# RWKV input projection moved to split-precision (high/low float32r) matmuls, sharing the FFN's split helpers

A Trainium2 kernel in raw Bass, reviewed for correctness before it was run.

## The reference

~~~python
import functools
import jax, jax.numpy as jnp
from jax import lax
import numpy as np
D_MODEL = 1024
BATCH = 1
SEQ = 1024
DEPTH = 1
DEC_BATCH = 8
DEC_SEQ = 1
PAST_LEN = 1024
PAGE_SIZE = 128
N_META = 16
D_RWKV = D_MODEL // 2
RWKV_HEAD = 64
H_RWKV = D_RWKV // RWKV_HEAD
LORA_DECAY = 64
LORA_A = 64
LORA_GATE = 128
D_FOX = D_MODEL // 2
FOX_HEAD = 64
H_FOX = D_FOX // FOX_HEAD
D_FF = 4 * D_MODEL
Q_BLOCK = 128
D_SHIFT = 3 * D_RWKV + LORA_DECAY + LORA_A + LORA_GATE
D_FOX_IN = 3 * D_FOX + H_FOX
D_GATES = 2 * D_MODEL
D_IN = D_SHIFT + D_FOX_IN + D_GATES
RMS_EPS = 1e-6
GN_EPS = 64e-5
kernel_name = 'rwkv7_fox_gated_hybrid_step'
def rms_norm(x, g):
    xf = x.astype(jnp.float32)
    y = xf * lax.rsqrt(jnp.mean(xf * xf, axis=-1, keepdims=True) + RMS_EPS)
    return (y * g.astype(jnp.float32)).astype(x.dtype)
def wkv_scan(r, decay, k, v, kk, a, state0):
    def step(state, inp):
        r_t, w_t, k_t, v_t, kk_t, a_t = inp
        s_kk = jnp.einsum('bhvk,bhk->bhv', state, kk_t)
        state = (state * w_t[:, :, None, :]
                 - s_kk[..., None] * (kk_t * a_t)[:, :, None, :]
                 + v_t[..., None] * k_t[:, :, None, :])
        return state, jnp.einsum('bhvk,bhk->bhv', state, r_t)
    xs = tuple(jnp.moveaxis(z, 1, 0) for z in (r, decay, k, v, kk, a))
    state, ys = lax.scan(step, state0, xs)
    return jnp.moveaxis(ys, 0, 1), state
def rwkv_time_mix(u_r, shift_prev, wkv0, lw):
    f32 = jnp.float32
    bsz, t = u_r.shape[:2]
    prev = jnp.concatenate([shift_prev[:, None, :].astype(u_r.dtype), u_r[:, :-1]], axis=1)
    us = u_r + lw['mu_shift'] * (prev - u_r)
    cuts = [D_RWKV, 2 * D_RWKV, 3 * D_RWKV, 3 * D_RWKV + LORA_DECAY, 3 * D_RWKV + LORA_DECAY + LORA_A]
    r, k, v, zw, za, zg = jnp.split(us, cuts, axis=-1)
    w_raw = -jax.nn.softplus(-(lw['w0'] + jnp.tanh(zw) @ lw['w_decay_up']).astype(f32)) - 0.5
    decay = jnp.exp(-jnp.exp(w_raw))
    a = jax.nn.sigmoid((lw['a0'] + za @ lw['w_a_up']).astype(f32))
    g = (jax.nn.sigmoid(zg) @ lw['w_g_up']).astype(f32)
    heads = lambda z: z.astype(f32).reshape(bsz, t, H_RWKV, RWKV_HEAD)
    r, k, v, decay, a = heads(r), heads(k), heads(v), heads(decay), heads(a)
    k_k = lw['k_k'].astype(f32).reshape(H_RWKV, RWKV_HEAD)
    k_a = lw['k_a'].astype(f32).reshape(H_RWKV, RWKV_HEAD)
    kk = k * k_k
    kk = kk / jnp.maximum(jnp.sqrt(jnp.sum(kk * kk, axis=-1, keepdims=True)), 1e-12)
    k = k * (1.0 + (a - 1.0) * k_a)
    y, wkv = wkv_scan(r, decay, k, v, kk, a, wkv0.astype(f32))
    mu = jnp.mean(y, axis=-1, keepdims=True)
    var = jnp.mean(jnp.square(y - mu), axis=-1, keepdims=True)
    y = ((y - mu) * lax.rsqrt(var + GN_EPS)).reshape(bsz, t, D_RWKV)
    y = y * lw['ln_x_w'].astype(f32) + lw['ln_x_b'].astype(f32)
    bonus = jnp.sum(r * k * lw['r_k'].astype(f32), axis=-1, keepdims=True) * v
    out = (y + bonus.reshape(bsz, t, D_RWKV)) * g
    return out.astype(u_r.dtype), u_r[:, -1], wkv.astype(wkv0.dtype)
def _fox_block(q, cq, pq, k, v, ck, pk):
    s = jnp.einsum('bhqd,bhkd->bhqk', q, k).astype(jnp.float32) * (FOX_HEAD ** -0.5)
    s = s + cq[..., :, None] - ck[..., None, :]
    s = jnp.where(pk[None, :] <= pq[:, None], s, -jnp.inf)
    p = jax.nn.softmax(s, axis=-1)
    return jnp.einsum('bhqk,bhkd->bhqd', p.astype(v.dtype), v)
def fox_attention(q, cq, pq, k, v, ck, pk):
    bsz, nh, nq, dh = q.shape
    if nq <= Q_BLOCK:
        return _fox_block(q, cq, pq, k, v, ck, pk)
    nb = -(-nq // Q_BLOCK)
    pad = nb * Q_BLOCK - nq
    qb = jnp.pad(q, ((0, 0), (0, 0), (0, pad), (0, 0))).reshape(bsz, nh, nb, Q_BLOCK, dh).transpose(2, 0, 1, 3, 4)
    cqb = jnp.pad(cq, ((0, 0), (0, 0), (0, pad))).reshape(bsz, nh, nb, Q_BLOCK).transpose(2, 0, 1, 3)
    pqb = jnp.pad(pq, (0, pad)).reshape(nb, Q_BLOCK)
    out = lax.map(lambda blk: _fox_block(blk[0], blk[1], blk[2], k, v, ck, pk), (qb, cqb, pqb))
    out = out.transpose(1, 2, 0, 3, 4).reshape(bsz, nh, nb * Q_BLOCK, dh)
    return out[:, :, :nq]
def attend_prompt(q, k, v, lf):
    bsz, t = q.shape[:2]
    pos = jnp.arange(t, dtype=jnp.int32)
    c = jnp.cumsum(lf, axis=1).transpose(0, 2, 1)
    qh, kh, vh = q.transpose(0, 2, 1, 3), k.transpose(0, 2, 1, 3), v.transpose(0, 2, 1, 3)
    m = N_META
    o_meta = fox_attention(qh[:, :, :m], c[:, :, :m], pos[:m], kh[:, :, :m], vh[:, :, :m], c[:, :, :m], pos[:m])
    o_real = fox_attention(qh[:, :, m:], c[:, :, m:], pos[m:], kh, vh, c, pos)
    o = jnp.concatenate([o_meta, o_real], axis=2)
    return o.transpose(0, 2, 1, 3).reshape(bsz, t, D_FOX)
def attend_sample(k_pool, v_pool, lf_pool, page_table, q, k, v, lf):
    nb, n_pages = page_table.shape
    past = n_pages * k_pool.shape[1]
    t = q.shape[1]
    k_past = k_pool[page_table].reshape(nb, past, H_FOX, FOX_HEAD)
    v_past = v_pool[page_table].reshape(nb, past, H_FOX, FOX_HEAD)
    lf_past = lf_pool[page_table].reshape(nb, past, H_FOX).astype(jnp.float32)
    k_all = jnp.concatenate([k_past, k.astype(k_past.dtype)], axis=1).transpose(0, 2, 1, 3)
    v_all = jnp.concatenate([v_past, v.astype(v_past.dtype)], axis=1).transpose(0, 2, 1, 3)
    c = jnp.cumsum(jnp.concatenate([lf_past, lf], axis=1), axis=1).transpose(0, 2, 1)
    pos = jnp.arange(past + t, dtype=jnp.int32)
    o = fox_attention(q.transpose(0, 2, 1, 3).astype(k_all.dtype), c[:, :, past:], pos[past:], k_all, v_all, c, pos)
    return o.transpose(0, 2, 1, 3).reshape(nb, t, D_FOX).astype(q.dtype)
def decoder_layer(x, shift_prev, wkv0, attend, lw):
    bsz, t = x.shape[:2]
    h = rms_norm(x, lw['norm_mix'])
    u = h @ lw['w_in']
    u_r, u_f, u_g = jnp.split(u, [D_SHIFT, D_SHIFT + D_FOX_IN], axis=-1)
    o_r, new_shift, new_wkv = rwkv_time_mix(u_r, shift_prev, wkv0, lw)
    q, k, v, f_logit = jnp.split(u_f, [D_FOX, 2 * D_FOX, 3 * D_FOX], axis=-1)
    q = q.reshape(bsz, t, H_FOX, FOX_HEAD)
    k = k.reshape(bsz, t, H_FOX, FOX_HEAD)
    v = v.reshape(bsz, t, H_FOX, FOX_HEAD)
    lf = jax.nn.log_sigmoid((f_logit + lw['b_forget']).astype(jnp.float32))
    o_f = attend(q, k, v, lf)
    g_r, g_f = jnp.split(u_g, 2, axis=-1)
    merged = jax.nn.sigmoid(g_r) * (o_r @ lw['w_br_rwkv']) + jax.nn.sigmoid(g_f) * (o_f @ lw['w_br_fox'])
    x = x + merged @ lw['w_out']
    h2 = rms_norm(x, lw['norm_ffn'])
    x = x + jnp.square(jax.nn.relu(h2 @ lw['w_ffn_up'])) @ lw['w_ffn_down']
    return x, (new_shift, new_wkv, k, v, lf.astype(x.dtype))
def setup_inputs(seed: int = 0) -> dict:
    key = jax.random.key(seed)
    ks = jax.random.split(key, 32)
    f32 = jnp.float32
    nrm = lambda kk, shape, s: s * jax.random.normal(kk, shape, f32)
    n_pages = PAST_LEN // PAGE_SIZE
    n_used = DEC_BATCH * n_pages
    n_pool = n_used + max(1, n_used // 4)
    perm = jax.random.permutation(ks[0], n_pool)
    page_table = perm[:n_used].reshape(DEC_BATCH, n_pages).astype(jnp.int32)
    L = DEPTH
    return {
        'x_prompt': nrm(ks[1], (BATCH, SEQ, D_MODEL), 1.0),
        'x_sample': nrm(ks[2], (DEC_BATCH, DEC_SEQ, D_MODEL), 1.0),
        'state_shift': nrm(ks[3], (L, DEC_BATCH, D_SHIFT), 1.0),
        'state_wkv': nrm(ks[4], (L, DEC_BATCH, H_RWKV, RWKV_HEAD, RWKV_HEAD), 0.3),
        'cache_k': nrm(ks[5], (L, n_pool, PAGE_SIZE, H_FOX, FOX_HEAD), 1.0),
        'cache_v': nrm(ks[6], (L, n_pool, PAGE_SIZE, H_FOX, FOX_HEAD), 1.0),
        'cache_logf': jax.nn.log_sigmoid(3.0 + nrm(ks[7], (L, n_pool, PAGE_SIZE, H_FOX), 1.0)),
        'page_table': page_table,
        'meta_tokens': nrm(ks[8], (N_META, D_MODEL), 1.0),
        'norm_mix': 1.0 + nrm(ks[9], (L, D_MODEL), 0.02),
        'w_in': nrm(ks[10], (L, D_MODEL, D_IN), D_MODEL ** -0.5),
        'mu_shift': jax.random.uniform(ks[11], (L, D_SHIFT), f32),
        'w0': -2.0 + nrm(ks[12], (L, D_RWKV), 0.5),
        'w_decay_up': nrm(ks[13], (L, LORA_DECAY, D_RWKV), LORA_DECAY ** -0.5),
        'a0': nrm(ks[14], (L, D_RWKV), 0.1),
        'w_a_up': nrm(ks[15], (L, LORA_A, D_RWKV), LORA_A ** -0.5),
        'w_g_up': nrm(ks[16], (L, LORA_GATE, D_RWKV), LORA_GATE ** -0.5),
        'k_k': 0.85 + nrm(ks[17], (L, D_RWKV), 0.05),
        'k_a': 1.0 + nrm(ks[18], (L, D_RWKV), 0.05),
        'r_k': nrm(ks[19], (L, H_RWKV, RWKV_HEAD), 0.1),
        'ln_x_w': 1.0 + nrm(ks[20], (L, D_RWKV), 0.02),
        'ln_x_b': nrm(ks[21], (L, D_RWKV), 0.02),
        'b_forget': jax.random.uniform(ks[22], (L, H_FOX), f32, 1.0, 5.0),
        'w_br_rwkv': nrm(ks[23], (L, D_RWKV, D_MODEL), D_RWKV ** -0.5),
        'w_br_fox': nrm(ks[24], (L, D_FOX, D_MODEL), D_FOX ** -0.5),
        'w_out': nrm(ks[25], (L, D_MODEL, D_MODEL), D_MODEL ** -0.5),
        'norm_ffn': 1.0 + nrm(ks[26], (L, D_MODEL), 0.02),
        'w_ffn_up': nrm(ks[27], (L, D_MODEL, D_FF), D_MODEL ** -0.5),
        'w_ffn_down': nrm(ks[28], (L, D_FF, D_MODEL), D_FF ** -0.5),
        'norm_final': 1.0 + nrm(ks[29], (D_MODEL,), 0.02),
    }
def reference(x_prompt, x_sample, state_shift, state_wkv, cache_k, cache_v, cache_logf, page_table,
              meta_tokens, norm_mix, w_in, mu_shift, w0, w_decay_up, a0, w_a_up, w_g_up, k_k, k_a, r_k,
              ln_x_w, ln_x_b, b_forget, w_br_rwkv, w_br_fox, w_out, norm_ffn, w_ffn_up, w_ffn_down,
              norm_final):
    bsz = x_prompt.shape[0]
    meta = jnp.broadcast_to(meta_tokens[None].astype(x_prompt.dtype), (bsz, N_META, D_MODEL))
    xp = jnp.concatenate([meta, x_prompt], axis=1)
    xs = x_sample
    p_shift, p_wkv, p_k, p_v, p_lf = [], [], [], [], []
    s_shift, s_wkv, s_k, s_v, s_lf = [], [], [], [], []
    for l in range(DEPTH):
        lw = {
            'norm_mix': norm_mix[l], 'w_in': w_in[l], 'mu_shift': mu_shift[l], 'w0': w0[l],
            'w_decay_up': w_decay_up[l], 'a0': a0[l], 'w_a_up': w_a_up[l], 'w_g_up': w_g_up[l],
            'k_k': k_k[l], 'k_a': k_a[l], 'r_k': r_k[l], 'ln_x_w': ln_x_w[l], 'ln_x_b': ln_x_b[l],
            'b_forget': b_forget[l], 'w_br_rwkv': w_br_rwkv[l], 'w_br_fox': w_br_fox[l],
            'w_out': w_out[l], 'norm_ffn': norm_ffn[l], 'w_ffn_up': w_ffn_up[l],
            'w_ffn_down': w_ffn_down[l],
        }
        shift0 = jnp.zeros((bsz, D_SHIFT), xp.dtype)
        wkv0 = jnp.zeros((bsz, H_RWKV, RWKV_HEAD, RWKV_HEAD), xp.dtype)
        xp, (sh, wk, kr, vr, lr) = decoder_layer(xp, shift0, wkv0, attend_prompt, lw)
        p_shift.append(sh); p_wkv.append(wk); p_k.append(kr); p_v.append(vr); p_lf.append(lr)
        attend = functools.partial(attend_sample, cache_k[l], cache_v[l], cache_logf[l], page_table)
        xs, (sh, wk, kr, vr, lr) = decoder_layer(xs, state_shift[l], state_wkv[l], attend, lw)
        s_shift.append(sh); s_wkv.append(wk); s_k.append(kr); s_v.append(vr); s_lf.append(lr)
    y_prompt = rms_norm(xp[:, N_META:], norm_final)
    y_sample = rms_norm(xs, norm_final)
    return (y_prompt, y_sample,
            jnp.stack(p_shift), jnp.stack(p_wkv), jnp.stack(p_k), jnp.stack(p_v), jnp.stack(p_lf),
            jnp.stack(s_shift), jnp.stack(s_wkv), jnp.stack(s_k), jnp.stack(s_v), jnp.stack(s_lf))
_drawn_inputs = setup_inputs
def setup_inputs(seed=0):
    import zlib
    import numpy as np
    out = dict(_drawn_inputs(seed))
    spreads = {}
    factors = {'k_k': 25.417,
     'ln_x_w': 21.747,
     'ln_x_b': 22.068,
     'norm_ffn': 3.221,
     'norm_final': 24.936,
     'cache_logf': 24.239,
     'r_k': 4.428}
    for name, (base, spread) in spreads.items():
        noise = np.random.default_rng([zlib.crc32(name.encode()), seed]).standard_normal(out[name].shape)
        drawn = base * np.exp(spread * noise) if base else spread * noise
        out[name] = __import__('jax').numpy.asarray(drawn.astype(out[name].dtype))
    for name, factor in factors.items():
        out[name] = (out[name] * factor).astype(out[name].dtype)
    return out
~~~

## The kernel before

This version passed the check below.

Parts that the change does not touch are left out, as marked.

~~~python
from contextlib import ExitStack
import numpy as np
import concourse.bass as bass
from concourse import mybir
from concourse.alu_op_type import AluOpType as ALU
F32 = mybir.dt.float32
F32R = mybir.dt.float32r
I32 = mybir.dt.int32
ACT = mybir.ActivationFunctionType
AX = mybir.AxisListType
P = 128
D = 1024
KT = D // P
T_META, SEQ, DEC = 16, 1024, 8
TP = T_META + SEQ
TS = TP + DEC
TT = 1050
NG, G = 3, TT // 3
C = 104
NC = TP // C
HD = 64
NH = 8
HP = NH // 2
PAGE, NPG, POOL = 128, 8, 80
VW = NH * HD + NH
FF_CH = 4
RW_T = 14
SCALE = HD ** -0.5
E_HALF = 0.6065306597126334
C_ID, C_ONE, C_BLK, C_SUF = 0, 128, 256, 384
C_AM = 512
C_CM = C_AM + C
C_LV = C_CM + 2 * C
N_LV = 7
C_ALL = C_LV + N_LV * C
V_NM, V_NF, V_NL, V_MU, V_W0, V_A0, V_KK, V_KA, V_RK, V_LW, V_LB, V_EPS, V_GEPS, V_BF = (
    0, 8, 16, 24, 38, 42, 46, 50, 54, 58, 62, 66, 67, 68)
V_ALL = 70
PV_RW, PV_FOX, PV_GATE, PV_BR, PV_OUT, PV_FF = 7, 6, 8, 8, 4, 32
# ... lines 40 to 44 left out
PAIRS = V_FF0 + PV_FF
PV_FILL = PV_FOX + PV_GATE
C_FOX = PV_FOX
SB_COLS = 56904
class Order:
    def __init__(self, eng, sem):
        self.eng, self.sem, self.base, self.n = eng, sem, 0, 0
    def __call__(self, ins):
        self.n += 1
        ins.then_inc(self.sem, 1)
        self.eng.wait_ge(self.sem, self.base + self.n)
    def enter(self, i, per, first=0):
        self.outer, self.per = self.base + self.n, per
        self.base, self.n = i * per + (self.outer - first * per), 0
    def leave(self, count):
        assert self.n == self.per, ("steps in the loop's body", self.n, self.per)
        self.base, self.n = self.outer + count * self.per, 0
# ... lines 62 to 72 left out
def build(nc, A):
    with ExitStack() as ctx:
        def sem(name):
            return ctx.enter_context(nc.semaphore(name))
        ctx.enter_context(nc.sbuf_tensor("sb", [P, SB_COLS], F32))
        sb_at = nc.sbuf_base - 4 * SB_COLS
        PT_SB = ctx.enter_context(nc.sbuf_tensor("page_ids", [1, DEC * NPG], I32))
        PS = ctx.enter_context(nc.psum_tensor("ps", [P, 8, 512], F32))
        chunk_dram = nc.dram_tensor("chunk_dram", [P, NC, 6, HP, C], F32, kind="Internal").ap()
        bg_dram = nc.dram_tensor("bg_dram", [P, 2 * HP, TT], F32, kind="Internal").ap()
        gate_dram = nc.dram_tensor("gate_dram", [2 * KT, P, TT], F32, kind="Internal").ap()
        cneg_dram = nc.dram_tensor("cneg_dram", [NH, TP], F32, kind="Internal").ap()
        samp_dram = nc.dram_tensor("samp_dram", [6, DEC, NH * HD], F32, kind="Internal").ap()
        ysamp_dram = nc.dram_tensor("ysamp_dram", [DEC, NH, HD], F32, kind="Internal").ap()
        def own(name, at, *dims, dtype=F32):
            assert at + int(np.prod(dims)) <= SB_COLS
            return nc.alloc_sbuf_tensor_at(name, [P, *dims], dtype, offset=sb_at + 4 * at).ap()
        placed = 0
        def keep_tensor(name, *dims):
            nonlocal placed
            at, placed = placed, placed + -(-int(np.prod(dims)) // 8) * 8
            return own(name, at, *dims)
        cst = keep_tensor("constants", C_ALL)
        W = keep_tensor("weights", 2, D)
        wl = keep_tensor("lora_weights", 512)
        wg = keep_tensor("gate_weights", 512)
        wf = keep_tensor("forget_weights", KT, NH)
        par = keep_tensor("params", V_ALL)
        lfT = keep_tensor("log_forget", TT)
        ht_at = placed
        HT = keep_tensor("normed", KT, TT)
        FX = keep_tensor("fox", 12, TT)
        ar = placed
        arena = own("arena", ar, SB_COLS - ar)
        def view(at, *dims):
            n = int(np.prod(dims))
            assert ar <= at and at + n <= SB_COLS, (at, n)
            v = arena[:, at - ar:at - ar + n]
            if len(dims) == 2:
                v = v.rearrange("p (a b) -> p a b", a=dims[0])
            if len(dims) == 3:
                v = v.rearrange("p (a b c) -> p a b c", a=dims[0], b=dims[1])
            if len(dims) == 4:
                v = v.rearrange("p (a b c d) -> p a b c d", a=dims[0], b=dims[1], c=dims[2])
            return v
        class Region:
            def __init__(self, at, n):
                self.at, self.end = at, at + n
            def take(self, *dims):
# ... lines 122 to 128 left out
        XT = view(ar, KT, TT)
        RW = view(ar, RW_T, TT)
        YT = view(SB_COLS - HP * TT, HP, TT)
        d_col = view(SB_COLS - HP * TT - 6 * HP * DEC, 6, HP, DEC)
        ar_end = SB_COLS - HP * TT - 6 * HP * DEC
        ident = cst[:, C_ID:C_ID + P]
        ones = cst[:, C_ONE:C_ONE + P]
# ... lines 136 to 143 left out
        unit_done = sem("unit_done")
        evac = [sem("evac0"), sem("evac1")]
        act_order, dve_order = sem("act_order"), sem("dve_order")
        out_stored, kv_stored, sh_stored = sem("out_stored"), sem("kv_stored"), sem("sh_stored")
        sp_stored = sem("sp_stored")
        sq_ready, sq_added = sem("sq_ready"), sem("sq_added")
        ssum_ready, rms_ready, h_ready = sem("ssum_ready"), sem("rms_ready"), sem("h_ready")
        sub_done, sub_read = sem("sub_done"), sem("sub_read")
        w_hi, w_split = [sem("w_hi0"), sem("w_hi1")], [sem("w_split0"), sem("w_split1")]
        h_hi, h_raw = sem("h_hi"), sem("h_raw")
        norms = []
        for n in range(2):
            norms.append((own(f"squares{n}", ar + KT * TT, 2, TT), view(ar + (KT + 2) * TT, TT),
                          view(ar + (KT + 3) * TT, TT)))
        norms.append((own("squares2", ht_at + 2 * KT * TT, 2, TT), FX[:, 10, :], FX[:, 11, :]))
        HS = own("h_split", ht_at, 2, KT, TT, dtype=F32R)
        FS = own("ff_split", ar + KT * TT, 2, KT, TT, dtype=F32R)
        WS = own("w_split", ar + 3 * KT * TT, 2, 2, D, dtype=F32R)
        def pe_unit(pe, v, s, x, nk=KT, late=True):
            pe.wait_ge(w_in[s], 16 * (v + 1))
            if not isinstance(v, int) or v > 0:
                pe.wait_ge(evac[s], v - PV_FILL if late else v)
            for k in range(nk):
                for g in range(NG):
                    last = pe.matmul(PS[:, 3 * s + g, 0:G], W[:, s, k * P:(k + 1) * P],
                                     x[:, k, g * G:(g + 1) * G], start=(k == 0), stop=(k == nk - 1))
            last.then_inc(unit_done, 1)
        def pe_unit_split(pe, v, s, x, ready=None):
            pe.wait_ge(w_split[s], v - (V_FF0 - 1))
            pe.wait_ge(evac[s], v - PV_FILL)
            for k in range(KT):
                if ready is not None:
                    ready(k)
                for wh, xh in ((0, 0), (0, 1), (1, 0)):
                    for g in range(NG):
                        last = pe.matmul(PS[:, 3 * s + g, 0:G], WS[:, s, wh, k * P:(k + 1) * P],
                                         x[:, xh, k, g * G:(g + 1) * G], start=(k == 0 and wh + xh == 0),
                                         stop=(k == KT - 1 and wh == 1))
            last.then_inc(unit_done, 1)
        def act_split(act, v, s, wait=True):
            act.wait_ge(w_in[s], 16 * (v + 1))
            if wait:
                act.wait_ge(unit_done, 2 * v + s - 1)
            act.copy(WS[:, s, 0], W[:, s]).then_inc(w_hi[s], 1)
        def dve_split(dve, v, s):
            dve.wait_ge(w_hi[s], v - (V_FF0 - 1))
            dve.tensor_tensor(WS[:, s, 1], W[:, s], WS[:, s, 0], ALU.subtract).then_inc(w_split[s], 1)
        def pe_norm(pe, n):
            sqsum = norms[n][1]
            pe.wait_ge(sq_added, KT * (n + 1))
            for g in range(NG):
                last = pe.matmul(PS[:, g, 0:G], ones, sqsum[:, g * G:(g + 1) * G], start=True, stop=True)
            last.then_inc(ssum_ready, 1)
        def act_square(act, n, k, slot):
            if n or k >= 2:
                act.wait_ge(sq_added, k + (KT * n - 1))
            act.activation(norms[n][0][:, slot],
                           XT[:, k, :] if isinstance(k, int) else
                           XT[:, bass.ds(k, 1), :].rearrange("p o n -> p (o n)"), ACT.Square)\
               .then_inc(sq_ready, 1)
        def act_rms(act, n):
            act.wait_ge(ssum_ready, n + 1)
            act.activation(g3(norms[n][2]), grp(0), ACT.Sqrt, scale=1.0 / D,
                           bias=par[:, V_EPS:V_EPS + 1]).then_inc(rms_ready, 1)
        def dve_add_square(dve, n, k, slot):
            sq, sqsum, rstd = norms[n]
            dve.wait_ge(sq_ready, k + (KT * n + 1))
            if n or k:
                dve.wait_ge(sq_added, k + KT * n)
            dve.tensor_tensor(sqsum, sqsum, sq[:, slot], ALU.add).then_inc(sq_added, 1)
        def dve_rms(dve, n, order):
            dve.wait_ge(rms_ready, n + 1)
            order(dve.reciprocal(norms[n][2], norms[n][2]))
        def normed(dve, n, k, gain, dst):
            return dve.scalar_tensor_tensor(dst, XT[:, k, :], par[:, gain + k:gain + k + 1], norms[n][2],
                                            ALU.mult, ALU.mult)
        class Filler:
            def __init__(self, pe, v):
                self.pe, self.v = pe, v
                self.left = [(s, g, k) for s in range(2) for g in range(NG) for k in range(KT)]
            def run(self, n=None):
                for s, g, k in self.left[:n]:
                    m = NG * s + g
# ... lines 227 to 230 left out
                    last = self.pe.matmul(PS[:, 6 + m % 2, 0:G], W[:, s, k * P:(k + 1) * P],
                                          HT[:, k, g * G:(g + 1) * G], start=(k == 0), stop=(k == KT - 1))
                    if k == KT - 1:
                        last.then_inc(unit_done if g == NG - 1 else sub_done, 1)
                self.left = self.left[n:] if n is not None else []
        def act_fill(act, v, m, dst):
# ... lines 237 to 239 left out
            else:
                act.wait_ge(sub_done, 4 * v + (2 * s + g + 1 - 4 * V_FOX0))
            act.copy(dst, PS[:, 6 + m % 2, 0:G]).then_inc(sub_read, 1)
        f_ready, f_read, lf_ready = sem("f_ready"), sem("f_read"), sem("lf_ready")
        cneg_stored, cneg_in = sem("cneg_stored"), [sem("cneg_in0"), sem("cneg_in1")]
# ... lines 245 to 260 left out
        vnat = view(ar_end - NC * 512, NC, 512)
        r_f = Region(ar_end - NC * 512 - 2 * TT, 2 * TT)
        f_neg, f_t = r_f.take(TT), r_f.take(TT)
        f_c, f_ones = f_neg[:, 0:TP], f_t[:, 0:TP]
        tiles = [(hl, qt) for hl in range(2) for qt in range(NC)]
        N_IT = len(tiles)
        groups = [-(-(qt + 1) // 4) for _, qt in tiles]
        N_GR = sum(groups)
# ... lines 269 to 277 left out
        kp_used, vp_used = sem("kp_used"), sem("vp_used")
        r_da = Region(r_att.at, ar_end - NC * 512 - r_att.at)
        slots = HT.rearrange("p a b -> p (a b)")
        Kp = [slots[:, s * NPG * VW:s * NPG * VW + NPG * HP * PAGE]
              .rearrange("p (g h t) -> p g h t", g=NPG, h=HP) for s in range(2)]
        Vp = [slots[:, s * NPG * VW:(s + 1) * NPG * VW].rearrange("p (g n) -> p g n", g=NPG) for s in range(2)]
        DA_COL = P
        DA_AT = (4, 8, 12, 16)
        NDA = len(DA_AT)
# ... lines 287 to 289 left out
        qkbd = r_da.take(HP, DEC, 2)
        lfd = r_da.take(DEC, NH)
        da_bias = r_da.take(DEC, NPG, NH)
        da_s = r_da.take(DEC, NPG, NH)
        da_own = r_da.take(DEC * NH)
        da_mx = r_da.take(DEC * NH)
        da_c1 = r_da.take(1)
        da_dg = r_da.take(DEC * NH)
        da_po = r_da.take(DEC * NH)
        da_den = r_da.take(DEC * NH)
        da_o = r_da.take(HP, DEC)
        mixed, mix_order = sem("mixed"), sem("mix_order")
        lora_in = sem("lora_in")
        pp, pa, pd = sem("prep_pe"), sem("prep_act"), sem("prep_dve")
        LW, KK, BB = FX[:, 0:HP, :], FX[:, HP:2 * HP, :], FX[:, 2 * HP:3 * HP, :]
        r_rw = Region(ar + RW_T * TT, ar_end - ar - RW_T * TT)
        BG = r_rw.take(2 * HP, TT)
        BON, GT = BG[:, 0:HP], BG[:, HP:2 * HP]
        sh_in = r_rw.take(RW_T, DEC)
        sh_out = r_rw.take(RW_T, DEC + 1)
        mtmp = r_rw.take(TT)
        ptmp = [YT[:, 0, :], YT[:, 1, :]]
        d_col_ready = sem("d_col_ready")
        prep_stored, bg_stored, bg_back = sem("prep_stored"), sem("bg_stored"), sem("bg_back")
        st_in, g_stored, g_back = sem("st_in"), [sem("g_stored0"), sem("g_stored1")], [sem("g_back0"), sem("g_back1")]
        r_ch = Region(ar, ar_end - ar)
        CH = r_ch.take(6, HP, C)
        SGs = r_ch.take(2, TT)
        Lc, Lm = r_ch.take(HP, C), r_ch.take(HP, C)
        E1, E2, E3 = r_ch.take(HP, C), r_ch.take(HP, C), r_ch.take(HP, C)
        AR = r_ch.take(HP, 2, C)
# ... lines 321 to 324 left out
        MK = r_c2.take(NH, 2, C)
        MB = r_c2.take(NH, 2, C)
# ... lines 327 to 329 left out
        WT = r_c2.take(HP, C)
        NU = r_c2.take(512)
# ... lines 332 to 334 left out
        LEVELS = range(1, N_LV)
# ... lines 336 to 342 left out
        ch_dve = Steps(sem("ch_dve"), [f"scan_{p}" for p in range(HP)] + ["lm", "r", "k", "b", "a", "nat_b", "nat_v"]
                       + [f"mask_{m}{i}" for i in range(2) for m in "kb"] + ["xt_init"]
                       + [f"x_{lv}_{q}_{t}" for lv in LEVELS for q in range(2)
                          for t in (("x", "xt") if lv < N_LV - 1 else ("xt",))]
                       + ["sum", "mean", "state", "center", "sq", "var", "norm"])
        ch_pool = Steps(sem("ch_pool"), [f"bm_{lv}" for lv in range(N_LV)])
# ... lines 349 to 366 left out
        MG = FX[:, HP:3 * HP, :]
        r_m = Region(ar + KT * TT, 5 * TT + 2 * TT)
        GR = r_m.take(2, TT)
        SG = r_m.take(2, TT)
        gtmp = r_m.take(TT)
        RL = [norms[2][0][:, s] for s in range(2)]
# ... lines 373 to 376 left out
        def _(sp):
            def load_w(v, s, wait=True):
                if wait:
                    sp.wait_ge(unit_done, 2 * v + s - 1)
                sp.dma_start(W[:, s, :], A["wu"][bass.ds(2 * v + s, 1), :, :].rearrange("o p n -> (o p) n")
                             if not isinstance(v, int) else A["wu"][2 * v + s]).then_inc(w_in[s], 16)
            def load_pairs(v0, v1):
                with sp.Fori(v0, v1) as v:
                    load_w(v, 0)
# ... lines 386 to 389 left out
            sp.dma_start(par, A["par"]).then_inc(consts_in, 16)
            load_w(0, 0, wait=False)
            load_w(0, 1, wait=False)
            sp.dma_start(wf, A["wf"]).then_inc(consts_in, 16)
            sp.dma_start(wl, A["wl"]).then_inc(consts_in, 16)
            sp.dma_start(wg, A["wg"]).then_inc(consts_in, 16)
            sp.dma_start(PT_SB[:, :], A["page_table"]).then_inc(ids_in, 16)
            sp.wait_ge(h_ready, KT)
            sp.dma_start(sh_in, A["sh"]).then_inc(lora_in, 16)
            load_pairs(1, V_FOX0 + 1)
            sp.wait_ge(mixed, RW_T)
            sp.dma_start(A["o_sh"], sh_out).then_inc(sh_stored, 16)
            def keep_tile(kind, p, src):
# ... lines 403 to 410 left out
            def load_chunk(c):
                src = chunk_dram[:, c] if isinstance(c, int) else chunk_dram[:, bass.ds(c, 1)]\
                    .rearrange("p o a b t -> p (o a) b t")
                sp.dma_start(CH, src).then_inc(st_in, 16)
            def sp_chunk(c, gates, more):
                if more:
                    sp.wait_ge(ch_dve.sem, ch_dve.after(c, "a"))
# ... lines 418 to 515 left out
            for i in range(HP):
                if i:
                    load_cneg(i)
                load, used = (load_keys, kp_used) if i < HP // 2 else (load_values, vp_used)
                load_round(load, used, NDA * (i % 2) + 2)
                if i % 2 == 0:
# ... lines 522 to 526 left out
            sp.dma_start(XT, A["xt"]).then_inc(x_back, 16)
            def gates_back(n):
                for s in range(2):
                    src = gate_dram[2 * n + s] if isinstance(n, int) else gate_dram[bass.ds(2 * n + s, 1)]\
                        .rearrange("o p n -> (o p) n")
                    sp.dma_start(GR[:, s], src).then_inc(g_back[s], 16)
            gates_back(0)
            with sp.Fori(1, KT) as n:
                sp.wait_ge(sg_ready, 2 * n)
                gates_back(n)
                load_w(n + V_BR0, 0)
                load_w(n + V_BR0, 1)
            load_pairs(V_OUT0, V_FF0 + 1)
            with sp.Fori(V_FF0 + 1, PAIRS) as v:
                for s in range(2):
                    sp.wait_ge(w_split[s], v - V_FF0)
                    load_w(v, s, wait=False)
            for k in range(KT):
                sp.wait_ge(h_ready, 2 * KT + k + 1)
                sp.dma_start(A["o_y"][:, k, :], HT[:, k, :]).then_inc(out_stored, 16)
            sp.wait_ge(kv_stored, 16)
            sp.wait_ge(sp_stored, 16)
            sp.wait_ge(out_stored, 16 * (2 + KT))
        @block.tensor
        def _(pe):
            pe.wait_ge(consts_in, 80)
            pe_norm(pe, 0)
            pe.wait_ge(h_ready, KT)
            pe_unit(pe, 0, 0, HT)
            pe_unit(pe, 0, 1, HT)
            with pe.Fori(1, PV_RW) as v:
                pe_unit(pe, v, 0, HT, late=False)
                pe_unit(pe, v, 1, HT, late=False)
            pe.wait_ge(evac[0], PV_RW)
            pe.wait_ge(evac[1], PV_RW)
            pe.wait_ge(pa, 2)
            for p in range(HP):
                for m in range(2):
                    if p:
                        pe.wait_ge(pa, 2 + 2 * p - 1 + m)
                    rows = slice(m * HD, (m + 1) * HD)
                    for g in range(NG):
                        last = pe.matmul(PS[:, 3 * m + g, 0:G], wl[rows, p * P:(p + 1) * P],
                                         RW[rows, 12, g * G:(g + 1) * G], start=True, stop=True)
                    last.then_inc(pp, 1)
            for p in range(HP):
                for m in range(2):
                    if p == 0:
                        pe.wait_ge(pa, 10)
                    pe.wait_ge(pd, 3 * p + 1 + m)
                    if p and m == 0:
                        pe.wait_ge(pa, 10 + p)
                    if p and m == 1:
                        pe.wait_ge(pd, 3 * p)
                    for g in range(NG):
# ... lines 582 to 584 left out
            for p in range(HP):
                if p == 0:
                    pe.wait_ge(pa, 2 + 3 * HP)
                else:
                    pe.wait_ge(pa, 2 + 3 * HP + p)
                for g in range(NG):
                    last = pe.matmul(PS[:, g, 0:G], wg[:, p * P:(p + 1) * P],
                                     RW[:, 13, g * G:(g + 1) * G], start=True, stop=True)
                last.then_inc(pp, 1)
            pe.wait_ge(pd, 3 * HP)
# ... lines 595 to 739 left out
            pe.wait_ge(f_read, 1)
            pe.wait_ge(sub_read, 2 + 2 * NG * PV_FILL)
            pe.wait_ge(ds_act, 2 + HP)
            pe.wait_ge(da_step, 1)
# ... lines 744 to 821 left out
            bias4 = PS[:, 7, :].rearrange("p (b g h) -> p b g h", b=DEC, g=NPG)
            pe.matmul(PS[:, 7, :], suf, lfp.rearrange("p b g h -> p (b g h)"), start=True, stop=False)
            for s in range(1, NPG):
                pe.matmul(bias4[:, :, 0:NPG - s, :], ones, lfp[:, :, s:NPG, :], start=False, stop=False)
            last = pe.matmul(bias4, ones[0:NH, :],
                             lfd[0:NH].unsqueeze(2).to_broadcast([NH, DEC, NPG, NH]), start=False, stop=True)
            last.then_inc(da_ready, 1)
            last = pe.matmul(PS[:, 5, 0:DEC * NH].rearrange("p (b a h) -> p a b h", b=DEC, a=HP), ones,
# ... lines 830 to 837 left out
            pe.matmul(PS[:, 4, 384:384 + DEC * NH], ones, da_den, start=True, stop=True)\
              .then_inc(da_ready, 1)
            with pe.Fori(HP // 2, HP) as i:
                pe_pair(i, HP // 2, vp_in, pe_values)
            pe.wait_ge(da_step, 6)
            with pe.Fori(V_BR0, V_OUT0) as v:
                pe_unit(pe, v, 0, YT, HP)
                pe_unit(pe, v, 1, FX, HP)
            pe.wait_ge(mg_ready, KT)
            with pe.Fori(V_OUT0, V_OUT0 + PV_OUT) as v:
                pe_unit(pe, v, 0, MG)
                pe_unit(pe, v, 1, MG)
            pe.wait_ge(evac[0], V_FF0 - PV_FILL)
            pe_norm(pe, 1)
            pe.wait_ge(rms_ready, 2)
            pe_unit_split(pe, V_FF0, 0, HS, lambda k: pe.wait_ge(h_ready, KT + 1 + k))
            pe_unit_split(pe, V_FF0, 1, HS)
            def pe_up(c, j):
                pe_unit_split(pe, KT * c + j + V_FF0, 0, HS)
                pe_unit_split(pe, KT * c + j + V_FF0, 1, HS)
            def pe_down(c):
                v0 = KT * c + (V_FF0 + KT // 2)
                pe_unit_split(pe, v0, 0, FS, lambda k: pe.wait_ge(ff_ready, KT * c + (k + 3)))
                pe_unit_split(pe, v0, 1, FS)
                with pe.Fori(1, KT // 2) as j:
                    pe_unit_split(pe, j + v0, 0, FS)
                    pe_unit_split(pe, j + v0, 1, FS)
            with pe.Fori(1, KT // 2) as j:
                pe_up(0, j)
            pe_down(0)
            with pe.Fori(1, FF_CH) as c:
                with pe.Fori(0, KT // 2) as j:
                    pe_up(c, j)
                pe_down(c)
            pe.wait_ge(evac[0], PAIRS - PV_FILL)
            pe_norm(pe, 2)
        @block.scalar
        def _(act):
            order = Order(act, act_order)
            act.wait_ge(consts_in, 80)
            act.wait_ge(x_in, 64)
            for k in range(KT):
                act_square(act, 0, k, k % 2)
            act_rms(act, 0)
            def keep(v, s, dst):
                act.wait_ge(unit_done, 2 * v + s + 1)
                act.copy(g3(dst), grp(s)).then_inc(evac[s], 1)
            act.wait_ge(h_ready, KT)
            with act.Fori(0, PV_RW) as v:
                for s in range(2):
                    keep(v, s, RW[:, bass.ds(2 * v + s, 1), :].rearrange("p o n -> p (o n)"))
            act.wait_ge(mixed, RW_T)
            act.activation(RW[0:HD, 12, :], RW[0:HD, 12, :], ACT.Tanh).then_inc(pa, 1)
            act.activation(RW[:, 13, :], RW[:, 13, :], ACT.Sigmoid).then_inc(pa, 1)
            for p in range(HP):
                for m, dst, par0 in ((0, LW, V_W0), (1, BB, V_A0)):
                    act.wait_ge(pp, 2 * p + m + 1)
                    act.activation(g3(dst[:, p]), grp(m), ACT.Sigmoid,
                                   bias=par[:, par0 + p:par0 + p + 1]).then_inc(pa, 1)
            for p in range(HP):
                act.wait_ge(pp, 2 * HP + 2 * p + 1)
                act.activation(g3(ptmp[0]), grp(0), ACT.Sqrt).then_inc(pa, 1)
            for p in range(HP):
                act.wait_ge(pp, 4 * HP + p + 1)
                act.copy(g3(GT[:, p]), grp(0)).then_inc(pa, 1)
            act.wait_ge(pd, 3 * HP)
            for kind, src in ((1, KK), (2, BB), (3, RW[:, HP:2 * HP]), (4, RW[:, 0:HP]), (5, RW[:, 2 * HP:3 * HP])):
                order(act.copy(d_col[:, kind], src[:, :, TP:TS]))
            order(act.activation(d_col[:, 0], LW[:, :, TP:TS], ACT.Exp))
            act.sem_inc(d_col_ready, 1)
# ... lines 908 to 919 left out
            def act_chunk(c, gates):
                def out(m):
                    if gates:
                        gate_out(c - C_FOX, m)
                    else:
                        s, g = divmod(m, NG)
                        act_fill(act, c + V_FOX0, m, FX[:, bass.ds(2 * c + s, 1), g * G:(g + 1) * G]
# ... lines 927 to 994 left out
            for t in range(NC):
                act.wait_ge(vt_ready, t + 1)
                act.copy(vnat[0:C, t, :], PS[0:C, 3 + t % 2, :]).then_inc(vt_read, 1)
            with act.Fori(NC - C_FOX, PV_GATE) as x:
                for m in range(2 * NG):
# ... lines 1000 to 1053 left out
            with act.Fori(0, PV_OUT) as j:
                for s in range(2):
                    act.wait_ge(evac[s], j + (V_OUT0 - PV_FILL + 1))
                    act_square(act, 1, 2 * j + s, s)
            act_split(act, V_FF0, 0)
            act_rms(act, 1)
            for k in range(KT):
                act.wait_ge(h_raw, k + 1)
                act.copy(HS[:, 0, k], norms[1][0][:, k % 2]).then_inc(h_hi, 1)
                if k == 2:
                    act_split(act, V_FF0, 1)
            def act_up(c):
                with act.Fori(0, KT // 2) as j:
                    for s in range(2):
                        act.wait_ge(unit_done, 2 * KT * c + 2 * j + (2 * V_FF0 + s + 1))
                        act.wait_ge(ff_ready, KT * c + 2 * j + (s + 1))
                        act.activation(g3(RL[s]), grp(s), ACT.Relu).then_inc(evac[s], 1)
                        act_split(act, KT * c + j + (V_FF0 + 1), s)
                        act.wait_ge(ff_raw, KT * c + 2 * j + (s + 1))
                        act.copy(FS[:, 0, bass.ds(2 * j + s, 1)].rearrange("p o n -> p (o n)"), RL[s])\
                           .then_inc(ff_hi, 1)
            with act.Fori(0, FF_CH - 1) as c:
                act_up(c)
                with act.Fori(0, KT // 2) as j:
                    for s in range(2):
                        act_split(act, KT * c + j + (V_FF0 + KT // 2 + 1), s)
            act_up(FF_CH - 1)
            for j in range(KT // 2):
                for s in range(2):
                    v = PAIRS - KT // 2 + j
                    act.wait_ge(evac[s], v + 1 - PV_FILL)
                    act_square(act, 2, 2 * j + s, s)
                    if v + 1 < PAIRS:
                        act_split(act, v + 1, s)
            act_rms(act, 2)
        @block.vector
        def _(dve):
            order = Order(dve, dve_order)
            dve.wait_ge(consts_in, 80)
            dve.wait_ge(x_in, 64)
            order(dve.memset(norms[0][1], 0.0))
            for k in range(KT):
                dve_add_square(dve, 0, k, k % 2)
            dve_rms(dve, 0, order)
            for k in range(KT):
                normed(dve, 0, k, V_NM, HT[:, k, :]).then_inc(h_ready, 1)
            dve.wait_ge(h_ready, KT)
            mix = Order(dve, mix_order)
            dve.wait_ge(lora_in, 16)
            mix(dve.memset(mtmp[:, TS:TT], 0.0))
            with dve.Fori(0, PV_RW) as i:
                mix.enter(i, 8)
                for s in range(2):
                    tile = bass.ds(2 * i + s, 1)
                    def cut(a, b):
                        return RW[:, tile, a:b].rearrange("p o n -> p (o n)")
                    dve.wait_ge(evac[s], i + 1)
                    mix(dve.tensor_copy(sh_out[:, tile, :], RW[:, tile, TP - 1:TS]))
                    mix(dve.tensor_tensor(mtmp[:, 1:TP], cut(0, TP - 1), cut(1, TP), ALU.subtract))
                    mix(dve.tensor_scalar(mtmp[:, 0:1], cut(0, 1), -1.0, None, ALU.mult))
                    mix(dve.tensor_tensor(mtmp[:, TP:TS], sh_in[:, tile, :].rearrange("p o n -> p (o n)"),
                                          cut(TP, TS), ALU.subtract))
                    dve.scalar_tensor_tensor(cut(0, TT), mtmp, par[:, bass.ds(2 * i + (V_MU + s), 1)],
                                             cut(0, TT), ALU.mult, ALU.add).then_inc(mixed, 1)
                    dve.wait_ge(mixed, 2 * i + (s + 1))
                mix.leave(PV_RW)
            for p in range(HP):
                r_, k_, v_ = RW[:, p, :], RW[:, HP + p, :], RW[:, 2 * HP + p, :]
                if p == 0:
                    dve.wait_ge(pa, 10)
                order(dve.tensor_scalar(LW[:, p], LW[:, p], -E_HALF, None, ALU.mult))
                order(dve.tensor_scalar(KK[:, p], k_, par[:, V_KK + p:V_KK + p + 1], None, ALU.mult))
                dve.tensor_tensor(ptmp[0], KK[:, p], KK[:, p], ALU.mult).then_inc(pd, 1)
                order(dve.tensor_scalar(mtmp, BB[:, p], 1.0, par[:, V_KA + p:V_KA + p + 1],
                                        ALU.subtract, ALU.mult))
                order(dve.scalar_tensor_tensor(k_, mtmp, 1.0, k_, ALU.add, ALU.mult))
                dve.scalar_tensor_tensor(ptmp[1], r_, par[:, V_RK + p:V_RK + p + 1], k_, ALU.mult, ALU.mult)\
                   .then_inc(pd, 1)
                dve.wait_ge(pa, 11 + p)
                order(dve.tensor_scalar(ptmp[0], ptmp[0], 1e-12, None, ALU.max))
                order(dve.reciprocal(ptmp[0], ptmp[0]))
                order(dve.tensor_tensor(KK[:, p], KK[:, p], ptmp[0], ALU.mult))
# ... lines 1136 to 1146 left out
            with dve.Fori(0, NC) as c:
# ... lines 1148 to 1154 left out
                for p in range(HP):
                    done(dve.tensor_tensor_scan(Lc[:, p], ones[:, 0:C], CH[:, 3, p], 0.0, ALU.mult, ALU.add),
                         f"scan_{p}")
                done(dve.tensor_tensor(Lm, Lc, CH[:, 3], ALU.subtract), "lm")
                wait(ch_act, "e1")
                done(dve.tensor_tensor(AR[:, :, 1], CH[:, 0], E1, ALU.mult), "r")
# ... lines 1161 to 1245 left out
            order(dve.tensor_tensor_scan(f_c[0:NH], f_ones[0:NH], lfT[0:NH, 0:TP], 0.0, ALU.mult, ALU.add))
            dve.tensor_scalar(f_c[0:NH], f_c[0:NH], -1.0, None, ALU.mult).then_inc(lf_ready, 1)
            dve.wait_ge(bg_back, 16)
            dve.wait_ge(ds_act, 2 + HP)
# ... lines 1250 to 1345 left out
            dve.tensor_tensor(da_s, da_s, da_mx.rearrange("p (b h) -> p b h", b=DEC).unsqueeze(2)
                              .to_broadcast([P, DEC, NPG, NH]), ALU.subtract).then_inc(da_step, 1)
            dve.wait_ge(da_exp, 2)
            dve.tensor_reduce(da_den.rearrange("p (b h) -> p b h", b=DEC), da_s.rearrange("p b g h -> p b h g"),
# ... lines 1350 to 1367 left out
            with dve.Fori(0, KT) as n:
                for s in range(2):
                    dst = MG[:, bass.ds(n, 1), :].rearrange("p o n -> p (o n)") if s == 0 else gtmp
                    dve.wait_ge(sg_ready, 2 * n + (s + 1))
                    dve.wait_ge(unit_done, 2 * n + (2 * V_BR0 + s + 1))
                    dve.tensor_tensor(g3(dst), g3(SG[:, s]), grp(s), ALU.mult).then_inc(evac[s], 1)
                    dve.wait_ge(evac[s], n + (V_BR0 - PV_FILL + 1))
                    dve.sem_inc(sg_used, 1)
                dst = MG[:, bass.ds(n, 1), :].rearrange("p o n -> p (o n)")
# ... lines 1377 to 1380 left out
            def residual(j, unit, s):
                dst = g3(XT[:, bass.ds(2 * j + s, 1), :].rearrange("p o n -> p (o n)"))
                dve.wait_ge(unit_done, unit)
                dve.tensor_tensor(dst, dst, grp(s), ALU.add).then_inc(evac[s], 1)
            with dve.Fori(0, PV_OUT) as j:
                for s in range(2):
# ... lines 1387 to 1392 left out
            def low_half(k):
                dve.wait_ge(h_hi, k + 1)
                dve.tensor_tensor(HS[:, 1, k], raw[:, k % 2], HS[:, 0, k], ALU.subtract).then_inc(h_ready, 1)
            for k in range(KT):
                if k >= 2:
                    dve.wait_ge(h_ready, KT + k - 1)
                normed(dve, 1, k, V_NF, raw[:, k % 2]).then_inc(h_raw, 1)
                if k:
# ... lines 1401 to 1404 left out
            def dve_up(c):
                with dve.Fori(0, KT // 2) as j:
                    for s in range(2):
                        dve.wait_ge(evac[s], KT * c + j + (V_FF0 - PV_FILL + 1))
                        dve.tensor_tensor(RL[s], RL[s], RL[s], ALU.mult).then_inc(ff_raw, 1)
                        dve_split(dve, KT * c + j + (V_FF0 + 1), s)
                        dve.wait_ge(ff_hi, KT * c + 2 * j + (s + 1))
                        dst = bass.ds(2 * j + s, 1)
                        dve.tensor_tensor(FS[:, 1, dst].rearrange("p o n -> p (o n)"), RL[s],
                                          FS[:, 0, dst].rearrange("p o n -> p (o n)"),
                                          ALU.subtract).then_inc(ff_ready, 1)
                        dve.wait_ge(ff_ready, KT * c + 2 * j + (s + 3))
            def dve_down(c, j, s):
                residual(j, 2 * KT * c + 2 * j + (2 * V_FF0 + KT + s + 1), s)
# ... lines 1419 to 1433 left out
            for k in range(KT):
                normed(dve, 2, k, V_NL, HT[:, k, :]).then_inc(h_ready, 1)
        @block.gpsimd
        def _(pool):
# ... lines 1438 to 1503 left out
_OUTS = {"o_y": (P, KT, TT), "o_kv": (P, 2 * HP, TT), "o_lf": (NH, TT), "o_sh": (P, RW_T, DEC + 1),
# ... lines 1505 to 1515 left out
def kernel(**inputs):
# ... lines 1517 to 1521 left out
    for name, a in lay_out({k: np.asarray(v) for k, v in inputs.items()}).items():
        a = np.ascontiguousarray(a)
        arrays["in_" + name] = a
        aps[name] = nc.dram_tensor("in_" + name, a.shape, mybir.dt.from_np(a.dtype), kind="ExternalInput").ap()
    for name, shape in _OUTS.items():
        aps[name] = nc.dram_tensor("out_" + name, shape, F32, kind="ExternalOutput").ap()
# ... lines 1528 to 1532 left out
~~~

## The change

The seven RWKV weight pairs of the input projection used plain float32 matmuls on `HT`. They now use the scheme the FFN already has: weights and normalized activations are each split into a float32r high part and a float32r remainder, and three products are summed in PSUM. The activation halves lie in the idle `FX` space and in the space `BG` takes later, and the split weights in the tail of `FX`. ScalarE makes the high parts and VectorE the remainders, interleaved with normalization and token-shift mixing, while the FFN's counts on `w_hi` and `w_split` move up by `PV_RW`.

~~~diff
--- before.py
+++ after.py
@@ -102,8 +102,9 @@
         ht_at = placed
         HT = keep_tensor("normed", KT, TT)
         FX = keep_tensor("fox", 12, TT)
         ar = placed
+        rw_end = ar + -(-RW_T * TT // 8) * 8
         arena = own("arena", ar, SB_COLS - ar)
         def view(at, *dims):
             n = int(np.prod(dims))
             assert ar <= at and at + n <= SB_COLS, (at, n)
@@ -167,28 +168,36 @@
                 for g in range(NG):
                     last = pe.matmul(PS[:, 3 * s + g, 0:G], W[:, s, k * P:(k + 1) * P],
                                      x[:, k, g * G:(g + 1) * G], start=(k == 0), stop=(k == nk - 1))
             last.then_inc(unit_done, 1)
-        def pe_unit_split(pe, v, s, x, ready=None):
-            pe.wait_ge(w_split[s], v - (V_FF0 - 1))
-            pe.wait_ge(evac[s], v - PV_FILL)
+        H0 = [own("h0_high", ht_at + KT * TT, KT, TT, dtype=F32R), own("h0_low", rw_end, KT, TT, dtype=F32R)]
+        WS0 = own("w0_split", ht_at + 2 * KT * TT, 2, 2, D, dtype=F32R)
+        h0_hi, h0_ready = sem("h0_hi"), sem("h0_ready")
+        RWKV, FFN = (WS0, 0, 0), (WS, PV_RW - V_FF0, PV_FILL)
+        def halves(x):
+            return x[:, 0], x[:, 1]
+        def pe_unit_split(pe, v, s, x, ready=None, of=FFN):
+            ws, shift, filled = of
+            pe.wait_ge(w_split[s], v + (shift + 1))
+            if not isinstance(v, int) or v > 0:
+                pe.wait_ge(evac[s], v - filled if filled else v)
             for k in range(KT):
                 if ready is not None:
                     ready(k)
                 for wh, xh in ((0, 0), (0, 1), (1, 0)):
                     for g in range(NG):
-                        last = pe.matmul(PS[:, 3 * s + g, 0:G], WS[:, s, wh, k * P:(k + 1) * P],
-                                         x[:, xh, k, g * G:(g + 1) * G], start=(k == 0 and wh + xh == 0),
+                        last = pe.matmul(PS[:, 3 * s + g, 0:G], ws[:, s, wh, k * P:(k + 1) * P],
+                                         x[xh][:, k, g * G:(g + 1) * G], start=(k == 0 and wh + xh == 0),
                                          stop=(k == KT - 1 and wh == 1))
             last.then_inc(unit_done, 1)
-        def act_split(act, v, s, wait=True):
+        def act_split(act, v, s, of=FFN):
             act.wait_ge(w_in[s], 16 * (v + 1))
-            if wait:
+            if not isinstance(v, int) or v > 0:
                 act.wait_ge(unit_done, 2 * v + s - 1)
-            act.copy(WS[:, s, 0], W[:, s]).then_inc(w_hi[s], 1)
-        def dve_split(dve, v, s):
-            dve.wait_ge(w_hi[s], v - (V_FF0 - 1))
-            dve.tensor_tensor(WS[:, s, 1], W[:, s], WS[:, s, 0], ALU.subtract).then_inc(w_split[s], 1)
+            act.copy(of[0][:, s, 0], W[:, s]).then_inc(w_hi[s], 1)
+        def dve_split(dve, v, s, of=FFN):
+            dve.wait_ge(w_hi[s], v + (of[1] + 1))
+            dve.tensor_tensor(of[0][:, s, 1], W[:, s], of[0][:, s, 0], ALU.subtract).then_inc(w_split[s], 1)
         def pe_norm(pe, n):
             sqsum = norms[n][1]
             pe.wait_ge(sq_added, KT * (n + 1))
             for g in range(NG):
@@ -301,9 +310,9 @@
         mixed, mix_order = sem("mixed"), sem("mix_order")
         lora_in = sem("lora_in")
         pp, pa, pd = sem("prep_pe"), sem("prep_act"), sem("prep_dve")
         LW, KK, BB = FX[:, 0:HP, :], FX[:, HP:2 * HP, :], FX[:, 2 * HP:3 * HP, :]
-        r_rw = Region(ar + RW_T * TT, ar_end - ar - RW_T * TT)
+        r_rw = Region(rw_end, ar_end - rw_end)
         BG = r_rw.take(2 * HP, TT)
         BON, GT = BG[:, 0:HP], BG[:, HP:2 * HP]
         sh_in = r_rw.take(RW_T, DEC)
         sh_out = r_rw.take(RW_T, DEC + 1)
@@ -538,9 +547,9 @@
                 load_w(n + V_BR0, 1)
             load_pairs(V_OUT0, V_FF0 + 1)
             with sp.Fori(V_FF0 + 1, PAIRS) as v:
                 for s in range(2):
-                    sp.wait_ge(w_split[s], v - V_FF0)
+                    sp.wait_ge(w_split[s], v + (PV_RW - V_FF0))
                     load_w(v, s, wait=False)
             for k in range(KT):
                 sp.wait_ge(h_ready, 2 * KT + k + 1)
                 sp.dma_start(A["o_y"][:, k, :], HT[:, k, :]).then_inc(out_stored, 16)
@@ -550,14 +559,14 @@
         @block.tensor
         def _(pe):
             pe.wait_ge(consts_in, 80)
             pe_norm(pe, 0)
-            pe.wait_ge(h_ready, KT)
-            pe_unit(pe, 0, 0, HT)
-            pe_unit(pe, 0, 1, HT)
+            pe.wait_ge(rms_ready, 1)
+            pe_unit_split(pe, 0, 0, H0, lambda k: pe.wait_ge(h0_ready, k + 1), of=RWKV)
+            pe_unit_split(pe, 0, 1, H0, of=RWKV)
             with pe.Fori(1, PV_RW) as v:
-                pe_unit(pe, v, 0, HT, late=False)
-                pe_unit(pe, v, 1, HT, late=False)
+                pe_unit_split(pe, v, 0, H0, of=RWKV)
+                pe_unit_split(pe, v, 1, H0, of=RWKV)
             pe.wait_ge(evac[0], PV_RW)
             pe.wait_ge(evac[1], PV_RW)
             pe.wait_ge(pa, 2)
             for p in range(HP):
@@ -849,20 +858,20 @@
                 pe_unit(pe, v, 1, MG)
             pe.wait_ge(evac[0], V_FF0 - PV_FILL)
             pe_norm(pe, 1)
             pe.wait_ge(rms_ready, 2)
-            pe_unit_split(pe, V_FF0, 0, HS, lambda k: pe.wait_ge(h_ready, KT + 1 + k))
-            pe_unit_split(pe, V_FF0, 1, HS)
+            pe_unit_split(pe, V_FF0, 0, halves(HS), lambda k: pe.wait_ge(h_ready, KT + 1 + k))
+            pe_unit_split(pe, V_FF0, 1, halves(HS))
             def pe_up(c, j):
-                pe_unit_split(pe, KT * c + j + V_FF0, 0, HS)
-                pe_unit_split(pe, KT * c + j + V_FF0, 1, HS)
+                pe_unit_split(pe, KT * c + j + V_FF0, 0, halves(HS))
+                pe_unit_split(pe, KT * c + j + V_FF0, 1, halves(HS))
             def pe_down(c):
                 v0 = KT * c + (V_FF0 + KT // 2)
-                pe_unit_split(pe, v0, 0, FS, lambda k: pe.wait_ge(ff_ready, KT * c + (k + 3)))
-                pe_unit_split(pe, v0, 1, FS)
+                pe_unit_split(pe, v0, 0, halves(FS), lambda k: pe.wait_ge(ff_ready, KT * c + (k + 3)))
+                pe_unit_split(pe, v0, 1, halves(FS))
                 with pe.Fori(1, KT // 2) as j:
-                    pe_unit_split(pe, j + v0, 0, FS)
-                    pe_unit_split(pe, j + v0, 1, FS)
+                    pe_unit_split(pe, j + v0, 0, halves(FS))
+                    pe_unit_split(pe, j + v0, 1, halves(FS))
             with pe.Fori(1, KT // 2) as j:
                 pe_up(0, j)
             pe_down(0)
             with pe.Fori(1, FF_CH) as c:
@@ -877,16 +886,25 @@
             act.wait_ge(consts_in, 80)
             act.wait_ge(x_in, 64)
             for k in range(KT):
                 act_square(act, 0, k, k % 2)
+            act_split(act, 0, 0, of=RWKV)
             act_rms(act, 0)
+            for k in range(KT):
+                act.wait_ge(h_ready, k + 1)
+                act.copy(H0[0][:, k], HT[:, k, :]).then_inc(h0_hi, 1)
+                if k == 2:
+                    act_split(act, 0, 1, of=RWKV)
             def keep(v, s, dst):
                 act.wait_ge(unit_done, 2 * v + s + 1)
                 act.copy(g3(dst), grp(s)).then_inc(evac[s], 1)
             act.wait_ge(h_ready, KT)
-            with act.Fori(0, PV_RW) as v:
+            with act.Fori(0, PV_RW - 1) as v:
                 for s in range(2):
                     keep(v, s, RW[:, bass.ds(2 * v + s, 1), :].rearrange("p o n -> p (o n)"))
+                    act_split(act, v + 1, s, of=RWKV)
+            for s in range(2):
+                keep(PV_RW - 1, s, RW[:, 2 * PV_RW - 2 + s, :])
             act.wait_ge(mixed, RW_T)
             act.activation(RW[0:HD, 12, :], RW[0:HD, 12, :], ACT.Tanh).then_inc(pa, 1)
             act.activation(RW[:, 13, :], RW[:, 13, :], ACT.Sigmoid).then_inc(pa, 1)
             for p in range(HP):
@@ -1094,30 +1112,44 @@
             order(dve.memset(norms[0][1], 0.0))
             for k in range(KT):
                 dve_add_square(dve, 0, k, k % 2)
             dve_rms(dve, 0, order)
+            def low_half0(k):
+                dve.wait_ge(h0_hi, k + 1)
+                dve.tensor_tensor(H0[1][:, k], HT[:, k, :], H0[0][:, k], ALU.subtract).then_inc(h0_ready, 1)
+            dve_split(dve, 0, 0, of=RWKV)
             for k in range(KT):
                 normed(dve, 0, k, V_NM, HT[:, k, :]).then_inc(h_ready, 1)
+                if k:
+                    low_half0(k - 1)
+                if k == 4:
+                    dve_split(dve, 0, 1, of=RWKV)
+            low_half0(KT - 1)
             dve.wait_ge(h_ready, KT)
             mix = Order(dve, mix_order)
             dve.wait_ge(lora_in, 16)
             mix(dve.memset(mtmp[:, TS:TT], 0.0))
-            with dve.Fori(0, PV_RW) as i:
-                mix.enter(i, 8)
+            def mix_pair(i, more):
                 for s in range(2):
                     tile = bass.ds(2 * i + s, 1)
                     def cut(a, b):
                         return RW[:, tile, a:b].rearrange("p o n -> p (o n)")
                     dve.wait_ge(evac[s], i + 1)
+                    if more:
+                        dve_split(dve, i + 1, s, of=RWKV)
                     mix(dve.tensor_copy(sh_out[:, tile, :], RW[:, tile, TP - 1:TS]))
                     mix(dve.tensor_tensor(mtmp[:, 1:TP], cut(0, TP - 1), cut(1, TP), ALU.subtract))
                     mix(dve.tensor_scalar(mtmp[:, 0:1], cut(0, 1), -1.0, None, ALU.mult))
                     mix(dve.tensor_tensor(mtmp[:, TP:TS], sh_in[:, tile, :].rearrange("p o n -> p (o n)"),
                                           cut(TP, TS), ALU.subtract))
                     dve.scalar_tensor_tensor(cut(0, TT), mtmp, par[:, bass.ds(2 * i + (V_MU + s), 1)],
                                              cut(0, TT), ALU.mult, ALU.add).then_inc(mixed, 1)
                     dve.wait_ge(mixed, 2 * i + (s + 1))
-                mix.leave(PV_RW)
+            with dve.Fori(0, PV_RW - 1) as i:
+                mix.enter(i, 8)
+                mix_pair(i, True)
+                mix.leave(PV_RW - 1)
+            mix_pair(PV_RW - 1, False)
             for p in range(HP):
                 r_, k_, v_ = RW[:, p, :], RW[:, HP + p, :], RW[:, 2 * HP + p, :]
                 if p == 0:
                     dve.wait_ge(pa, 10)
~~~

## The check

The check is the build for the chip, then a run in the instruction-level simulator with its race detector on. The run must end, and the outputs must be finite and agree with the reference within bounds. The ways it can end:

A. it passes
B. a data race: two accesses to the same memory (SBUF, PSUM or DRAM) that nothing orders, a PSUM bank conflict among them
C. a semaphore race: a wait that different increments can meet, or an increment or clear that is not ordered with a wait and can change what the wait sees
D. deadlock or hang: instructions wait on each other for ever, whether the build finds the cycle, the simulator stops, or the run times out
E. NaN or inf turns up in an output or on the way
F. wrong values: finite, but they differ from the reference by more than the check allows
G. a read of memory that was never written or still holds another tile's data, or an access out of bounds
H. the build refuses the kernel: no space, an operand or instruction that the hardware rules do not allow, or a check of the builder such as low-precision accumulation
I. the chip stops the program with an error

## The review, before the run

**Placement, the largest risk.** Counting columns gives `ht_at` = 5816, `FX` = [14216, 26816) and `ar` = 26816.
- `RW` ends at 41516, and `rw_end` rounds up to 41520.
- `h0_high` is [14216, 22616) and `WS0` is [22616, 26712). Both lie inside `FX`.
- `h0_low` is [41520, 49920), exactly the new `BG`. `sh_in`, `sh_out` and `mtmp` start at 49920, so the `sh_in` DMA and the `mtmp` memset miss it.
- `XT` and `norms[0]` end at 39416, so they miss it too.
- `r_rw` needs about 9700 of its 10992 columns.

**Reuse of that space.** `LW` and `BB` are written by ScalarE only after its last `keep` has waited for `unit_done` 14 and after `pp`. VectorE writes `KK` after `pa` reaches 10. `GT` follows `pp`. The visible prep code puts VectorE behind `pa` 10 before `BON` can be written. All of this comes after the last PE read of H0 and WS0.

**W slots.** PE no longer waits on `w_in` here. ScalarE does, in `act_split`. The load of v+1 waits for `unit_done` 2v+s+1. That unit waited for `w_split[s]` ≥ v+1, which follows both the VectorE and the ScalarE reads of `W[s]`. The load for v=7 waits for 13+s, which is also correct.

**WS0 slots.** `act_split(v+1, s)` waits for `unit_done` 2v+s+1, so PE has finished with the slot. VectorE follows through `w_hi`.

**Counts.** RWKV adds 7 to each `w_hi[s]` and `w_split[s]`: one before the loop and six inside it. The first FFN unit then waits for `V_FF0 + (PV_RW - V_FF0 + 1)` = 8. SP's first FFN reload also waits for 8. Both visible direct waits on `w_split` were shifted, and the `w_hi` wait sits in the shared helper. `evac[s]` totals 7: six in the loop and one after it.

**Start-up order.** ScalarE does the squares, `act_split(0,0)`, the rms, then the copies. VectorE splits slot 0 after the reciprocal. At k=4 it waits for `w_hi[1]`, which ScalarE raises after copy k=2. That copy needs only `h_ready` 3, so there is no cycle. `low_half0(k)` reads `HT[k]` after `h0_hi`, which follows `h_ready`, so the same-engine read-after-write is fenced.

**Steady state.** VectorE's `dve_split(i+1, s)` needs `w_hi[s]` ≥ i+2. That needs the load of pair i+1, which needs only unit (i, s), already evacuated. There is no circular wait.

**HT readers.** The old PE wait for `h_ready` ≥ KT is gone. `h0_ready` ≥ 8 implies it through ScalarE, so the later `Filler` reads of `HT` stay ordered. `RW` overwrites `XT` and `norms[0]` only after ScalarE's retained `act.wait_ge(h_ready, KT)`.

**PSUM.** `pe.wait_ge(rms_ready, 1)` protects banks 0–2 from the sqrt read. Afterwards `evac[s]` ≥ v guards banks 3s to 3s+2. The accumulation group starts at k=0 with high×high and stops on the last low×high product.

**Mix order.** One memset, then six trips of eight steps. `leave(PV_RW - 1)` puts the base at 49, and the peeled pair waits for 50 to 57. `mixed` reaches 14.

**Shapes and dtypes.** `x[xh][:, k, …]` gives [128, 350] for both the `H0` list and `halves(HS)`. The float32r outputs come from `act.copy` and `tensor_tensor`, as in the FFN. Every column of H0 and WS0 is written before it is read.

**Numerics.** The only dropped product is low×low, as in the FFN, which passed. Decay stays at or below one and the group norm has an epsilon, so a small error in u should not grow much.

**Least trust.** The peeled `mix_pair(PV_RW - 1, False)` calls `bass.ds` with a plain integer, where other helpers branch on `isinstance`. An integer start should reduce to an ordinary slice. The second doubt is the four-column shift of `BG` against regions defined in lines not shown.

Chances: A 86%, B 4%, C 1%, D 2%, E 1%, F 3%, G 1%, H 2%, I 0%.

Forecast: A.

## The result

The version passed the check.

## Which parts matter

Each of these was run through the same check:

- the change without its part at lines 853 to 882 (from `pe_unit_split(pe, V_FF0, 0, HS, lambda k: pe.wait_ge(h_ready, KT + 1 +`) of the kernel before: was refused by the build ("AssertionError: matmul contraction dimension (K) mismatch: lhsT has 128, rhs has 2 /   line 1554, in kernel: build(nc, aps) /   line 559, in build: @block.tensor")

## Why

The run passed, with its race detector on. The one ablation settles the operand shape and no ordering. The explanations below are read from the code, and every slip other than the ablated one is not run.

**Operand form.** `pe_unit_split` now indexes `x[xh][:, k, g * G:(g + 1) * G]`. For the `H0` list, `x[xh]` picks a half. For the single tensor `HS`, it would index the partition dimension. `halves(x)` returns `x[:, 0], x[:, 1]`, so both forms give 128 partitions. Without the part at lines 853 to 882, which holds the call-site edits and, by its line range, ScalarE's start-up additions, the build stopped in the TensorE block with "matmul contraction dimension (K) mismatch: lhsT has 128, rhs has 2". The 2 is the halves dimension moved into the partition place.

**Placement.** `HT` is columns 5816 to 14216 and must survive, since `Filler` reads it later. `h0_high` is 14216 to 22616 and `WS0` is 22616 to 26712; both lie in `FX`, which ends at 26816. `RW` ends at 41516, and `h0_low` is 41520 to 49920. Reusing `HS` would have put the high half over `HT`. An offset like that of `FS`, `ar + KT * TT`, would have put the low half under `RW`, which ScalarE fills while PE still reads.

**Shared counts.** `w_hi[s]` and `w_split[s]` now receive seven increments before the FFN: one at start-up and six in the loops. The first FFN unit waits for `v + (shift + 1)`, which is V_FF0 + PV_RW − V_FF0 + 1 = 8. SP's first FFN reload waits for 8 as well. Had SP kept `v - V_FF0`, it would have waited for 1, long since met, and could have overwritten `W[:, s]` before the FFN split had read it.

**Weight slots.** The load of pair v+1 waits for `unit_done` 2v+s+1. That unit waited for `w_split[s]`, which follows both reads of `W[:, s]`. `act_split` waits for the same `unit_done` before it rewrites the slot in `WS0`.

**Start-up.** VectorE issues `normed` for k = 0 to 4, then `dve_split(dve, 0, 1, of=RWKV)`, which needs `w_hi[1]`. ScalarE raises that after its copy for k = 2, which needs `h_ready` 3. VectorE issues five `normed` ahead of that split, so that count is met. With VectorE's split at k = 1 instead, VectorE would stand there with `h_ready` at 2, ahead of its `normed` for k = 2. ScalarE, at its copy for k = 2 and ahead of `act_split(act, 0, 1, of=RWKV)`, would wait for 3: a deadlock.

**Peeled mix.** After the memset, `enter` takes 1 as its outer count. Six trips of eight steps make 49, and `mix.leave(PV_RW - 1)` sets the base to 49. The last pair waits for 50 to 57. With `leave(PV_RW)` the base would be 57, and its first step would wait for 58 with the semaphore at 50.

**PSUM.** `start=(k == 0 and wh + xh == 0)` opens each bank's sum once per unit. With `start=(k == 0)`, the later products of k = 0 would each restart the sum. Banks are reused only after `evac[s]` reaches v. For unit 0 the sqrt's read is ordered by `rms_ready`. It is ordered a second time by `w_split[0]`, since VectorE splits that slot after `dve_rms`.

**Not settled.** The result gives no error figures, so it does not show how close the outputs come to the bounds. The lines left out hold the first writes to `BON` and the body of `Region.take`. No timing is shown.

## On a chip

The pass does not settle how the chip rounds the ScalarE and VectorE writes to float32r, or with what precision it multiplies float32r operands; nothing shown states either. The low half is formed by subtracting the rounded high half, so the accuracy of the three products depends on both.

## The review in hindsight

The forecast was right. Part of what it rested on was counting the shared semaphores through both phases: "RWKV adds 7 to each `w_hi[s]` and `w_split[s]`: one before the loop and six inside it", followed by the value 8 at the first FFN unit and at SP's reload. The start-up step was also worked through as a possible cycle and closed with `h_ready` 3.

The shape line, that `x[xh][:, k, …]` gives [128, 350] for both the `H0` list and `halves(HS)`, is the point that the ablation confirms from the other side.

One statement is right, though the order does not rest on the line it names alone: "`pe.wait_ge(rms_ready, 1)` protects banks 0–2 from the sqrt read." The wait does order it, but the first matmul already waits for `w_split[0]` ≥ 1 and `h0_ready` ≥ 1. Both come from VectorE after `dve_rms`, so the order would hold without that line. The forecast does not depend on this.

The place named as deserving least trust, `bass.ds` with a plain integer in the peeled `mix_pair`, built and ran.

## What to carry to other kernels

When a second phase starts to use a helper and its semaphores, add up all increments of the earlier phase and shift every wait of the later one, on every engine, reload waits included. When a helper's operand changes from one tensor to a list of halves, convert every caller: here an unconverted tensor had its partition dimension indexed and the build refused it. When several products share a PSUM sum, only the first may carry the start flag, since the Trainium skill's page "PSUM — Partial Sum Buffer" states that a later one makes the sum be overwritten without an error.
